# A change to a kernel

A Trainium2 kernel in Tile. Each change is traced through the code before it is run; then its result is given, and at the end why.

## The inputs

From the reference program:

~~~python
D_MODEL = 1024
BATCH = 1
SEQ = 512
DEPTH = 2
GRID_W = 64
CTX_LEN = 256
N_MIXERS = 3
EPS = 1e-6
N_HEADS = 16
N_KV_HEADS = 4
HEAD_DIM = D_MODEL // N_HEADS
Q_PER_KV = N_HEADS // N_KV_HEADS
QKV_DIM = (N_HEADS + 2 * N_KV_HEADS) * HEAD_DIM
ROPE_THETA = 10000.0
Q_BLOCK = 128
POOL_WINDOWS = (2, 4, 8, 16)
POOL_GROUP = D_MODEL // len(POOL_WINDOWS)
SSM_D_INNER = 2 * D_MODEL
SSM_HEAD_DIM = 64
SSM_HEADS = SSM_D_INNER // SSM_HEAD_DIM
SSM_GROUPS = 4
SSM_HPG = SSM_HEADS // SSM_GROUPS
SSM_STATE = 128
SSM_CONV = 4
SSM_CHUNK = 128
SSM_GN = SSM_GROUPS * SSM_STATE
SSM_CONV_DIM = SSM_D_INNER + 2 * SSM_GN
SSM_IN_DIM = SSM_D_INNER + SSM_CONV_DIM + 2 * SSM_HEADS
DT_MIN = 0.001
DT_MAX = 0.1
MOE_GROUPS = 4
MOE_EXPERTS_PER_GROUP = 8
MOE_EXPERTS = MOE_GROUPS * MOE_EXPERTS_PER_GROUP
MOE_TOPK = 2
MOE_HIDDEN = 512
MOE_BLOCK = 256
N_ATTN_LAYERS = (DEPTH + 2) // N_MIXERS
N_POOL_LAYERS = (DEPTH + 1) // N_MIXERS
N_SSM_LAYERS = DEPTH // N_MIXERS
~~~

The reference program's inputs, by name, type and shape:

~~~text
x: float32 [1, 512, 1024]
c: float32 [1, 1024]
ctx: float32 [1, 256, 1024]
c_ctx: float32 [1024]
w_ada: float32 [2, 1024, 6144]
b_ada: float32 [2, 6144]
norm_mix_g: float32 [2, 1024]
norm_ffn_g: float32 [2, 1024]
final_norm_g: float32 [1024]
attn_w_qkv: float32 [1, 1024, 1536]
attn_w_o: float32 [1, 1024, 1024]
attn_q_norm_g: float32 [1, 64]
attn_k_norm_g: float32 [1, 64]
pool_w: float32 [1, 4, 256, 256]
pool_scale: float32 [1, 1024]
ssm_w_in: float32 [0, 1024, 5184]
ssm_conv_w: float32 [0, 4, 3072]
ssm_conv_b: float32 [0, 3072]
ssm_dt_bias: float32 [0, 2, 32]
ssm_a_log: float32 [0, 2, 32]
ssm_d: float32 [0, 2, 32]
ssm_norm_g: float32 [0, 2048]
ssm_w_out: float32 [0, 2048, 1024]
moe_w_router_group: float32 [2, 1024, 4]
moe_w_router_expert: float32 [2, 1024, 32]
moe_w_gate_up: float32 [2, 32, 1024, 1024]
moe_w_down: float32 [2, 32, 512, 1024]
~~~

## The kernel

This version passes the check below. Parts that the changes do not touch are left out, as marked.

~~~python
from collections import deque
from contextlib import ExitStack
import numpy as np
import concourse.bass as bass
import concourse.tile as tile
from concourse import bacc, mybir
from concourse.bass import ds
from concourse.bass_utils import run_bass_kernel_spmd
F32 = mybir.dt.float32
F32R = mybir.dt.float32r
BF16 = mybir.dt.bfloat16
I32 = mybir.dt.int32
# ... lines 13 to 15 left out
PSUM = bass.MemoryType.PSUM
D = 1024
KD = D // 128
SEQ = 512
# ... lines 20 to 23 left out
HD = 64
# ... lines 25 to 28 left out
NE = 32
# ... lines 30 to 36 left out
EPS = 1e-6
BIG = 1e30
S8_SLOTS = 22
RING = 12
ADA_FIRST = 8
ADA_STEPS = (4, 4, 2, 2)
# ... lines 43 to 49 stand in the diff
for _n, _w in (("ident", 128), ("iota", SEQ), ("tcol", NT), ("w8", EPG), ("w4", NG),
               ("edge", 4 * 16), ("tri", 128), ("cos", NT * HD), ("sin", NT * HD)):
    _C[_n] = (_off, _off + _w)
    _off += _w
NCONST = _off
def make_consts():
    c = np.zeros((128, NCONST), np.float32)
# ... lines 57 to 80 left out
class Stream:
    def __init__(self, nc, pool):
        self.nc, self.pool = nc, pool
        self.todo, self.ready = deque(), deque()
        self.limit = 0
        self.out = 0
    def add(self, src, shape, key=None):
        self.todo.append((src, shape, key))
    def fill(self, limit=None):
        if limit is not None:
            self.limit = limit
        while self.todo and self.out < self.limit:
            src, shape, key = self.todo.popleft()
            t = self.pool.tile(shape, F32, tag="s8", name="wt")
            for z, part in enumerate(src if isinstance(src, list) else [src]):
                self.nc.sync.dma_start(t[:, z] if isinstance(src, list) else t, part)
            self.ready.append((key, t))
            self.out += 1
    def get(self, *key):
        while True:
# ... lines 101 to 104 left out
            self.fill(max(self.limit, self.out + 1))
    def done(self, n=1):
        self.out -= n
        self.fill()
def bcast_rows(ap, n):
    return bass.AP(tensor=ap.tensor, offset=ap.offset, ap=[[0, 128], [1, n]])
# ... lines 111 to 116 left out
class Banks:
    def __init__(self, pool, bufs, names=None):
        self.pool, self.bufs, self.names = pool, bufs, names or {}
    def tile(self, shape, dt, tag=None, name=None, bufs=None):
        tag = self.names.get(tag, tag)
        return self.pool.tile(shape, dt, tag=tag, name=name, bufs=self.bufs[tag])
class Fixed:
    def __init__(self, banks):
        self.tiles = {t: [banks.tile([128, 512], F32, tag=t, name="f" + t) for _ in range(n)] for t, n in banks.bufs.items()}
        self.n = dict.fromkeys(self.tiles, 0)
    def tile(self, shape, dt, tag=None, name=None, bufs=None):
        self.n[tag] += 1
        return self.tiles[tag][self.n[tag] % len(self.tiles[tag])]
class Kernel:
    def __init__(self, tc, a, out, stop=None):
        self.tc, self.nc, self.a, self.out, self.stop = tc, tc.nc, a, out, stop
    def build(self):
        tc, nc, a = self.tc, self.nc, self.a
        with ExitStack() as es:
            self.es = es
            pool = lambda s, name, bufs=1, **k: s.enter_context(tc.tile_pool(name=name, bufs=bufs, **k))
            self.pool = pool
            self.cp = pool(es, "const")
            self.dp = pool(es, "dram", space=bass.MemoryType.DRAM)
            self.sm = pool(es, "small", 2)
            self.s8 = pool(es, "s8", S8_SLOTS)
            es.enter_context(tc.manual_schedule())
            self.load_consts()
            self.plan_stream()
            with ExitStack() as sa:
                self.attention_layer(sa)
            with ExitStack() as sm:
                self.mp = pool(sm, "moe", 1)
# ... lines 150 to 159 stand in the diff
                if self.stop == "pool":
                    return self.dump_x()
                self.route()
                self.final(self.moe(1, self.prepare_final(), self.gained))
    def dump_x(self):
        for j in range(NT):
            self.nc.sync.dma_start(self.out[j * 128:(j + 1) * 128], self.x(j))
    def load_x(self):
        self.xt = [self.big([128, 2, D], F32, "x") for _ in range(2)]
        for j in range(NT):
            self.nc.sync.dma_start(self.x(j), self.a["x"][j * 128:(j + 1) * 128])
    def x(self, j):
        return self.xt[j // 2][:, j % 2]
    def load_consts(self):
# ... lines 174 to 180 left out
        self.xc = self.big([128, NC_, D], F32, "xc")
# ... lines 182 to 191 left out
        self.ones = cp.tile([128, 32], F32, name="ones")
        nc.vector.memset(self.ones, 1.0)
# ... lines 194 to 198 left out
    def gate_biases(self, i, queue):
        for h, m in enumerate((2, 5)):
            queue.dma_start(self.gates[64 * h:64 * h + 64].rearrange("(j c) n -> j c n", c=32)[:, 0],
                              self.a["b_ada"][i, m * D:(m + 1) * D].rearrange("(j n) -> j n", j=2))
# ... lines 203 to 205 left out
    def plan_stream(self):
        a = self.a
        st = self.st = Stream(self.nc, self.s8)
        def ada(i, b, ks=range(KD)):
            for k in ks:
                st.add(a["w_ada"][i][k * 128:(k + 1) * 128, b * 2048:(b + 1) * 2048], [128, 2048], ("ada", i, b, k))
        def qkv(n):
            for h in range(2):
                st.add(a["attn_w_qkv"][h * 512:(h + 1) * 512, n * 512:(n + 1) * 512].rearrange("(k p) n -> p k n", p=128),
# ... lines 215 to 222 left out
        def out(n, h):
            st.add(a["attn_w_o"][:, 4 * h:4 * h + 4, n * 512:(n + 1) * 512], [128, 4, 512], ("out", n, h))
# ... lines 225 to 232 left out
        def up(i, p):
            if p in ENDS:
                for k in range(KD):
                    st.add([rows2(a["moe_w_gate_up"][i, e], k // 2)[:, k % 2] for e in (2 * p, 2 * p + 1)], [128, 2, D])
                return
            for q in range(4):
                for e in (2 * p, 2 * p + 1):
                    st.add(rows2(a["moe_w_gate_up"][i, e], q), [128, 2, D])
        def down(i, p):
            if p == NPAIR - 1:
                for h in range(2):
                    for q in range(2):
                        st.add([rows2(a["moe_w_down"][i, e], q)[:, :, h * 512:(h + 1) * 512] for e in (2 * p, 2 * p + 1)],
                               [128, 2, 2, 512])
                return
            for q in range(2):
                for e in (2 * p, 2 * p + 1):
                    st.add(rows2(a["moe_w_down"][i, e], q), [128, 2, D])
# ... lines 251 to 270 left out
    def ada_part(self):
        nc = self.nc
        k, j = divmod(self.ada_k, 4)
        if j == 0:
            self.ada_w = self.st.get("ada", *self.ada_ib, k)
        nc.tensor.matmul(self.ada_ps[32 * j:32 * j + 32], self.cond[:, k], self.ada_w[:, j * 512:(j + 1) * 512],
                         start=(k == 0), stop=(k == KD - 1), tile_position=(0, 32 * j))
        if j == 3:
            self.st.done()
        self.ada_k += 1
        if self.ada_k == 4 * KD:
            self.ada_rows = self.sm.tile([128, 512], F32, name="ada_rows", bufs=1)
            nc.vector.tensor_copy(self.ada_rows, self.ada_ps)
    def ada_sums(self, i, b, other=()):
        nc = self.nc
        acc = self.big([128, 2048], F32, "acc")
        self.acc.append(acc)
        for k in range(KD):
            w = self.st.get("ada", i, b, k)
            for j in range(4):
                q = slice(j * 512, (j + 1) * 512)
                if k in other:
                    nc.scalar.activation(w[:, q] if k else acc[:, q], w[:, q], AF.Copy, scale=self.cond[:, k, 0:1])
                    if k:
                        nc.gpsimd.tensor_tensor(acc[:, q], acc[:, q], w[:, q], op=ALU.add)
                elif k == 0:
                    nc.vector.tensor_scalar(acc[:, q], w[:, q], self.cond[:, k, 0:1], None, op0=ALU.mult)
                else:
                    nc.vector.scalar_tensor_tensor(acc[:, q], w[:, q], self.cond[:, k, 0:1], acc[:, q], op0=ALU.mult, op1=ALU.add)
                if j == 3:
                    self.st.done()
                yield
    def ada_sums2(self, i, b):
        nc = self.nc
        acc = self.big([128, 2048], F32, "acc")
        self.acc.append(acc)
        for k in range(KD):
            w = self.st.get("ada", i, b, k)
            u, v = slice(0, ADA_CUT), slice(ADA_CUT, 2048)
            if k:
                nc.vector.scalar_tensor_tensor(acc[:, u], w[:, u], self.cond[:, k, 0:1], acc[:, u], op0=ALU.mult, op1=ALU.add)
                nc.scalar.activation(w[:, v], w[:, v], AF.Copy, scale=self.cond[:, k, 0:1])
                nc.gpsimd.tensor_tensor(acc[:, v], acc[:, v], w[:, v], op=ALU.add)
            else:
                nc.vector.tensor_scalar(acc[:, u], w[:, u], self.cond[:, k, 0:1], None, op0=ALU.mult)
                nc.scalar.activation(acc[:, v], w[:, v], AF.Copy, scale=self.cond[:, k, 0:1])
            self.st.done()
            yield
    def ada_total(self, i, b, no_dve=False):
        nc = self.nc
        p = self.bank("tr")
        acc = self.acc.popleft()
        for j in range(4):
            nc.tensor.matmul(p[32 * j:32 * j + 32], self.ones, acc[:, j * 512:(j + 1) * 512], start=True, stop=True,
                             tile_position=(0, 32 * j))
        rows = self.sm.tile([128, 512], F32, name="ada_rows", bufs=1)
        (nc.scalar.copy if no_dve else nc.vector.tensor_copy)(rows, p)
        return lambda: self.ada_place(i, b, rows, no_dve=no_dve)
    def ada_some(self, n):
        for _ in range(n):
# ... lines 331 to 370 left out
    def row_bcast(self, bank, m, g, eng=None):
        nc = self.nc
        for h in range(2):
            j = (0 if m == 2 else 2) + h
            p = bank("tr")
            nc.tensor.matmul(p, self.ident[:, 32 * j:32 * j + 1].to_broadcast([128, 128]), self.gates, start=True, stop=True)
            (nc.scalar.copy if eng is nc.scalar else nc.vector.tensor_copy)(g[:, h * 512:(h + 1) * 512], p)
    def rstd_steps(self, r, ss, first, name):
        nc, sm, n = self.nc, self.sm, r.shape[1]
# ... lines 380 to 389 left out
    def rstd_of(self, ss, n, d, name, fill=None):
        nc, sm = self.nc, self.sm
        v = sm.tile([128, n], F32, name=name + "v")
        nc.vector.tensor_scalar(v, ss, 1.0 / d, EPS, op0=ALU.mult, op1=ALU.add)
        r = sm.tile([128, n], F32, name=name + "r")
        nc.scalar.activation(r, v, AF.Sqrt)
        if fill:
            fill()
        nc.vector.reciprocal(r, r)
        t = sm.tile([128, n], F32, name=name + "t")
        nc.vector.tensor_mul(t, r, r)
        nc.vector.tensor_mul(t, t, v)
        nc.vector.tensor_scalar(t, t, -0.5, 1.5, op0=ALU.mult, op1=ALU.add)
        nc.vector.tensor_mul(r, r, t)
        return r
    def sumsq(self, xs, outs):
        nc = self.nc
        ss = self.sm.tile([128, len(xs)], F32, name="ss")
# ... lines 408 to 415 left out
        return self.s8.tile(shape, dt, tag="s8", name=name)
    def split(self, w, hi, lo, eng=None):
        self.nc.scalar.activation(hi, w, AF.Copy)
        (eng or self.nc.vector).tensor_tensor(lo, w, hi.bitcast(F32), op=ALU.subtract)
    def weight_parts(self, *key, engs=(None,)):
        whl, steps = {}, []
        def step(h, k):
            if k == 0:
                w = self.st.get(*key, h)
                for part in range(2):
                    whl[part, h] = self.big([128, 4, 512], F32R, "whl")
                whl[h] = w
            self.split(whl[h][:, k], whl[0, h][:, k], whl[1, h][:, k], engs[k % len(engs)])
            if k == 3:
                self.st.done()
        return whl, deque(lambda h=h, k=k: step(h, k) for h in range(2) for k in range(4))
# ... lines 432 to 451 left out
    def project(self, s1):
        nc, a, st, pool, sm, ps, ps3 = self.nc, self.a, self.st, self.pool, self.sm, self.ps, self.ps3
# ... lines 454 to 468 left out
        st.limit = 3
# ... lines 470 to 490 left out
        js = (4, 5)
        ss = sm.tile([128, 2], F32, name="ss2")
# ... lines 493 to 509 left out
        def h_make(cond, k):
            tg = f"q{k % 3 + 1}"
            h32 = tp.tile([128, 512], F32, tag=tg, bufs=2, name="h32")
            if cond == 0:
# ... lines 514 to 516 left out
                hi, lo = (hT[z, k // 4][:, k % 4] for z in range(2))
            else:
                hi, lo = (hT[z, 2][:, k:k + 2].rearrange("p k t -> p (k t)") for z in range(2))
# ... lines 520 to 527 left out
        for _ in range(4 * KD):
            self.ada_part()
        whl, work = self.weight_parts("qkv", 2, engs=(nc.vector, nc.gpsimd))
        js = range(NT)
        ss = sm.tile([128, NT], F32, name="ss4")
        for _ in range(4):
            work.popleft()()
        self.ada_end()
        for part in range(2):
# ... lines 537 to 548 left out
        def product(ch, j, whl, half=None):
            p = self.ps3.tile([128, 512], F32, tag="mm", name="pmm")
            if j < NT:
                self.matmul3(p, lambda z, k: hT[z, k // 4][:, k % 4, j * 128:(j + 1) * 128], whl, half=half)
            else:
                self.matmul3(p, lambda z, k: hT[z, 2][:, k, (j - NT) * 128:(j - NT + 1) * 128], whl, half=half)
            return p
        def turned(ch, j, p, meanwhile):
# ... lines 557 to 565 left out
            ss = sm.tile([128, nh], F32, name=f"ssh{nh}")
# ... lines 567 to 573 left out
            q2 = tp.tile([128, 8, HD], F32, name="q2", bufs=2)[:, :nh]
# ... lines 575 to 577 left out
            q3 = tp.tile([128, 8, HD], F32, name="q3", bufs=2)[:, :nh]
            nc.vector.tensor_tensor(q3, q1, tab[:, 0, j][:, None, :].to_broadcast([128, nh, HD]), op=ALU.mult)
            return ch, j, q3, q2
        def parted(ch, j, q3, q2, eng=nc.vector):
            if q2 is not None:
                q = q3 if eng is nc.vector else rest[:, 128:128 + 8 * HD].rearrange("p (h d) -> p h d", d=HD)
                eng.tensor_tensor(q, q3, q2, op=ALU.add)
                q3 = q
            hl = ap.tile([128, 8, 2, HD], F32R, name="hl")
            if eng is nc.gpsimd:
                eng.tensor_copy(hl[:, :, 0], q3)
                eng.tensor_tensor(hl[:, :, 1], q3, hl[:, :, 0].bitcast(F32), op=ALU.subtract)
            elif ch < 2:
                self.split(q3, hl[:, :, 0], hl[:, :, 1])
            else:
                self.split(q3[:, :, None, :].to_broadcast([128, NKV, 2, HD]), hl[:, :NKV], hl[:, NKV:])
            return ch, j, hl
        def place(ch, j, hl):
            tok = slice(j * 128, (j + 1) * 128)
            if self.kT is None:
                self.kT = [self.big([128, 2, NKEY], F32R, "kT") for _ in range(4)]
            if ch < 2 and j == 0:
                self.qT[ch] = [self.big([128, 4, SEQ], F32R, "qT") for _ in range(2)]
            for h4 in range(2):
                pt = self.ps3.tile([128, 512], F32R, tag="tr", name="pqt")
                for h in range(4):
                    nc.tensor.transpose(pt[:, h * 128:(h + 1) * 128], hl[:, 4 * h4 + h].rearrange("p a d -> p (a d)"), ident_r)
                if ch < 2:
                    later.append((self.qT[ch][h4][:, :, tok], pt.rearrange("p (h t) -> p h t", h=4)))
                else:
                    for kp in range(2):
                        later.append((self.kT[2 * kp + h4][:, :, tok],
                                      pt[:, kp * 256:(kp + 1) * 256].rearrange("p (h t) -> p h t", h=2)))
        later = []
        def placed():
            while later:
                nc.scalar.activation(*later.pop(0), AF.Copy)
# ... lines 615 to 628 left out
        def others(n, work):
            def meanwhile():
                if n - 2 in P2:
                    P3[n - 2] = parted(*P2.pop(n - 2))
                if work:
                    work.popleft()()
# ... lines 635 to 638 left out
            if work:
                work.popleft()()
            while P3:
                place(*P3.pop(min(P3)))
# ... lines 643 to 647 left out
        work = deque()
        for n, (ch, j) in enumerate(seq):
            if n in (0, 6, 10):
                while work:
                    work.popleft()()
                whl, (nxt, work) = whl if n == 0 else nxt, self.weight_parts("qkv", 0 if n == 0 else 1) if n < 10 else (None, deque())
            half = {1: lambda: chunks((3, 4, 5), range(3))}.get(n)
            P1[n] = ch, j, product(ch, j, whl, half)
# ... lines 656 to 660 left out
            others(n, work if n != 1 else None)
        N = len(seq)
# ... lines 663 to 665 left out
        hl = parted(*P2.pop(N - 1), nc.gpsimd)
        self.last = lambda: (place(*hl), placed())
        nc.scalar.activation(sm.tile([128, 1], F32, name="warm", bufs=1), self.ones[:, 0:1], AF.Exp)
        self.ada_some(ADA_FIRST)
    def attend(self):
        nc, st, sm, ps, ps3 = self.nc, self.st, self.sm, self.ps, self.ps3
# ... lines 672 to 674 left out
        def scores(n):
            kp, qt, gp, kvl = steps[n]
            P[n] = self.pp.tile([128, 2, NKEY], F32, name="P")
            for g in range(2):
                s = S[n, g] = ps3.tile([128, 1024], F32, tag="S", name="S")
                for n0, n1 in ((0, 512), (512, NKEY)):
                    for part in range(2):
                        nc.tensor.matmul(s[:, n0:n1], self.qT[kp][kvl][:, 2 * gp + g, qt * 128:(qt + 1) * 128],
                                         self.kT[2 * kp + part][:, kvl, n0:n1], start=(part == 0), stop=(part == 1))
                m = mx[n, g] = sm.tile([128, 1], F32, name="mx", bufs=4)
                nc.vector.tensor_reduce(m, s[:, :NKEY], axis=AX, op=ALU.max, negate=True)
        def expo(n):
            _, _, gp, kvl = steps[n]
            if n % 4 == 0:
                total[n // 4] = sm.tile([128, 4, 2], F32, name="total")
# ... lines 690 to 701 left out
        def values(n, cs):
            kp, qt, gp, _ = steps[n]
# ... lines 704 to 710 left out
            if gp == 1 and cs[-1] == NK - 1:
                over.append(n // 4)
        def divided(q):
            kp, qt = divmod(q, NT)
            hl = self.ohl[kp, qt // 2][:, :, :, qt % 2 * 128:(qt % 2 + 1) * 128]
            t = R.pop(q)
            nc.vector.tensor_tensor(t[:, 0], o.pop(q), t[:, 1], op=ALU.mult)
            self.split(t[:, 0].rearrange("p (g t) -> p g t", g=4), hl[:, 0], hl[:, 1], nc.gpsimd)
        def inverse(q):
            s = total.pop(q)
            nc.vector.reciprocal(s, s)
            t = self.ap.tile([128, 2, 512], F32, tag="hl", name="on") if q < 7 else self.pp.tile([128, 2, NKEY], F32, name="P")[:, :, :512]
# ... lines 723 to 726 left out
            r = ps.tile([128, 512], F32, tag=("ada", "o")[q % 2], name="r")
            for g in range(4):
                nc.tensor.transpose(r[:, g * 128:(g + 1) * 128], t[:, 0, g * 128:(g + 1) * 128], self.ident)
            nc.scalar.copy(t[:, 1], r)
        self.ssh = [sm.tile([128, NT], F32, name=f"ssx{h}", bufs=1) for h in range(2)]
        def half_square(j):
# ... lines 733 to 739 stand in the diff
                if n % 8 == 0:
                    self.ohl[n // 16, n // 8 % 2] = self.big([128, 2, 4, SEQ // 2], F32R, "ohl")
                scores(n)
            if n % 4 == 0 and 0 < n <= N:
                inverse(n // 4 - 1)
            if 0 < n <= N:
# ... lines 746 to 748 left out
            if n < N:
                expo(n)
                for _ in range(int(n not in ADA_REST) if n < 24 else 1 + n % 2):
                    next(sums[n // 12])
# ... lines 753 to 767 left out
            if n == N - 9:
                w1, work = self.weight_parts("out", 0, engs=(nc.gpsimd,))
            if N - 9 < n < N:
                st.limit = 2
                work.popleft()()
            if n in ADA_TOTALS:
                place = self.ada_total(*ADA_TOTALS[n])
# ... lines 775 to 782 stand in the diff
            if n == N - 3:
# ... lines 784 to 800 stand in the diff
        self.w2, self.sums = w2, sums[2]
    def norm_attended(self):
        nc, st, sm, mp, pm, w2 = self.nc, self.st, self.sm, self.mp, self.pm, self.w2
        self.norm_begin()
        self.route_begin()
        r, t = [], {}
        n = 0
        def turn(j, h):
            nonlocal n
            p = self.bank("tr")
            for k in range(4):
                nc.tensor.transpose(p[:, k * 128:(k + 1) * 128], self.x(j)[:, (4 * h + k) * 128:(4 * h + k + 1) * 128], self.ident)
            t[j, h] = mp.tile([128, 512], F32, tag="scat" if n % 3 else "aT", name="xT", bufs=2 if n % 3 else 1)
            n += 1
            nc.scalar.copy(t[j, h], p)
        def add(j, p):
            sl = slice(512, 1024)
            u = mp.tile([128, 512], F32, name="act")
            nc.vector.tensor_mul(u, p, self.gw[:, 0, sl])
# ... lines 820 to 839 stand in the diff
        def product(j, ks, p):
# ... lines 841 to 910 stand in the diff
        p = self.ps3.tile([128, 512], F32, tag="S", name="po")
        self.matmul3(p, lambda z, k: self.ohl[k // 4, j // 2][:, z, k % 4, j % 2 * 128:(j % 2 + 1) * 128], whl)
        return p
    def out_add(self, n, j, p):
        nc = self.nc
# ... lines 916 to 922 stand in the diff
        p = self.bank("tr")
        self.wr = lambda k: dst[:, k * (NG + NE):k * (NG + NE) + 128]
        for k in range(KD):
            nc.tensor.matmul(p[:, :128], B[:, k:k + 1].to_broadcast([128, 128]), self.wr(k), start=(k == 0), stop=(k == KD - 1))
        m = p[:, 128:128 + 2 * KD].rearrange("p (z q k) -> p z k q", z=2, k=2)
# ... lines 928 to 934 left out
        self.bw = self.sm.tile([128, NG + NE], F32, name="bw", bufs=1)
# ... lines 936 to 938 left out
    def norm_begin(self):
        self.parts = [[], []]
        self.L = self.sm.tile([128, NT, NG + NE], F32, name="L", bufs=1)
        self.lg = self.bank("lg")
    def norm_high(self, j, r):
        if j % 2 == 0:
            for z in range(2):
                self.parts[z].append(self.big([128, 2, D], F32R, "xnp"))
        hi, lo = (self.parts[z][j // 2][:, j % 2] for z in range(2))
        self.nc.scalar.activation(in_two(hi), by_two(self.x(j)), AF.Copy, scale=r)
        return hi, lo
    def norm_low(self, j, r, hi, lo, k):
        self.nc.vector.scalar_tensor_tensor(in_two(lo)[:, :, k], by_two(self.x(j))[:, :, k], r, in_two(hi.bitcast(F32))[:, :, k],
                                            op0=ALU.mult, op1=ALU.subtract)
    def split_norm(self, j, r, y=None):
        nc = self.nc
        hi, lo = self.norm_high(j, r)
        if y is None:
            for k in range(2):
                self.norm_low(j, r, hi, lo, k)
        else:
            nc.scalar.activation(in_two(y), by_two(self.x(j)), AF.Copy, scale=r)
            nc.gpsimd.tensor_tensor(lo, y, hi.bitcast(F32), op=ALU.subtract)
# ... lines 962 to 982 left out
    def choose(self, js):
        v = self.nc.vector
        n = js.stop - js.start
        b = lambda z, m: z.unsqueeze(len(z.shape)).to_broadcast(list(z.shape) + [m])
        L, og, both, le = self.L[:, js], self.og[:, js], self.both[:, js], self.le[:, js]
        def first(oh, src, best, order, m):
# ... lines 989 to 993 left out
            s = self.best[:, js]
# ... lines 995 to 997 left out
        v.tensor_reduce(self.m4[:, js], G, axis=AX, op=ALU.max)
        first(og, G, self.m4[:, js], self.w4, NG)
# ... lines 1000 to 1002 left out
        for c in range(2):
            top, oh8 = self.top[c][:, js], self.oh8[c][:, js]
            v.tensor_reduce(top, le, axis=AX, op=ALU.max)
            first(oh8, le, top, self.w8, EPG)
            if c == 0:
                v.scalar_tensor_tensor(le, oh8, -BIG, le, op0=ALU.mult, op1=ALU.add)
        two = self.two[:, js]
        v.tensor_add(two, self.oh8[0][:, js], self.oh8[1][:, js])
        self.spread(self.M, two, js)
    def spread(self, to, of, js):
        n = js.stop - js.start
        self.nc.vector.tensor_tensor(to[:, js].rearrange("p j (g e) -> p j g e", g=NG),
                                     of[:, :, None, :].to_broadcast([128, n, NG, EPG]),
                                     self.og[:, js].unsqueeze(3).to_broadcast([128, n, NG, EPG]), op=ALU.mult)
    def rank(self, js):
        nc, pr = self.nc, self.pr
        for j in js:
# ... lines 1020 to 1022 left out
        q = slice(js.start, js.stop)
        flat = lambda z: z.rearrange("p a b -> p (a b)")
        nc.vector.scalar_tensor_tensor(flat(self.rk[:, q]), pr[:, js.start * NE:js.stop * NE], 1.0, flat(self.M[:, q]), op0=ALU.add,
                                       op1=ALU.mult)
    def fullest_of(self):
        nc, pr = self.nc, self.pr
# ... lines 1029 to 1034 stand in the diff
        self.route_begin()
# ... lines 1036 to 1041 stand in the diff
        G, top = self.L[:, :, 0:NG], self.top
        pg = t([NT, NG], "pg")
        v.tensor_tensor(pg, G, self.m4[:, :, None].to_broadcast([128, NT, NG]), op=ALU.subtract)
        nc.scalar.activation(pg, pg, AF.Exp)
        gate = t([NT], "gate")
        v.tensor_reduce(gate, pg, axis=AX, op=ALU.add)
# ... lines 1048 to 1061 left out
    def slots(self):
# ... lines 1063 to 1066 left out
        yield
        pw = pm.tile([128, 512], F32, tag="c", name="pw")
        tmp = t([NT, NE], "tmp")
        for c in range(2):
# ... lines 1071 to 1073 left out
            ro = mp.tile([128, NT, 128], F32R, tag="scat", name="ro", bufs=2)
# ... lines 1075 to 1079 left out
            yield
# ... lines 1081 to 1083 left out
        sl = t([3, NE], "sl")
        v.tensor_copy(sl.rearrange("p a b -> p (a b)"), pw[:, :3 * NE])
        self.sinv, self.sw = t([NPAIR], "sinv"), t([NPAIR], "sw")
        for e in range(2):
            q = slice(64 * e, 64 * e + 64)
            v.tensor_copy(self.sinv[q], sl[q, 0, e::2])
            v.tensor_tensor(self.sw[q], sl[q, 1, e::2], sl[q, 2, e::2], op=ALU.add)
    def gather(self, i, k, OH, n, xe):
        nc, pm = self.nc, self.pm
        p = pm.tile([128, 512], F32, tag="t" if k % 2 else "ga", name="pga")
        z = 0
        for j in range(NT):
            for part in range(2):
                nc.tensor.matmul(p[:, :n], self.parts[part][j // 2][:, j % 2, k * 128:(k + 1) * 128], OH[:, j], start=(z == 0),
                                 stop=(z == 2 * NT - 1))
                z += 1
        self.modulated(i, k, p[:, :n], xe)
    def modulated(self, i, k, p, xe):
        nc = self.nc
        A, B = self.AB2[i][:, :KD], self.AB2[i][:, KD:]
        if k % 2:
            nc.vector.tensor_scalar(xe, p, A[:, k:k + 1], B[:, k:k + 1], op0=ALU.mult, op1=ALU.add)
        else:
            nc.scalar.activation(xe, p, AF.Identity, bias=B[:, k:k + 1], scale=A[:, k:k + 1])
    def up(self, xe, off, weights, after=lambda k: None):
# ... lines 1109 to 1111 left out
        for k in range(KD):
            w = weights(k)
            for h, p in enumerate((pg, pu)):
                for e in range(2):
                    nc.tensor.matmul(p[64 * e:64 * e + 64], xe(k)[:, off + 64 * e:off + 64 * e + 64],
# ... lines 1117 to 1130 left out
    def down(self, aT, weights, w, gf, after=lambda k: None):
        nc, mp, pm = self.nc, self.mp, self.pm
        py = [pm.tile([128, 512], F32, tag="y", name="py") for _ in range(2)]
# ... lines 1134 to 1140 left out
        y = self.big([128, 2, D], F32R, "y")
# ... lines 1142 to 1151 left out
    def scatter(self, inv):
        P = self.mp.tile([128, SEQ], F32R, name="scat", bufs=2)
        self.nc.vector.tensor_scalar(P, self.iota, inv, None, op0=ALU.is_equal)
        return P
    def combine(self, P, y, h, tags=("c",)):
        nc, pm = self.nc, self.pm
        def unit(j):
            p = pm.tile([128, 512], F32, tag=tags[j % len(tags)], name="pc")
            for part in range(2):
                nc.tensor.matmul(p, P[:, j * 128:(j + 1) * 128], y[:, part], start=(part == 0), stop=(part == 1))
# ... lines 1162 to 1164 left out
    def last_down(self, aT, w, gf, inv, after):
        nc, mp, pm, st = self.nc, self.mp, self.pm, self.st
        ss = [self.sm.tile([128, NT], F32, name=f"sq{h}") for h in range(2)]
        P = self.scatter(inv)
        py = [pm.tile([128, 512], F32, tag="y", name="py") for _ in range(2)]
        y = [self.big([128, 2, 512], F32R, "y") for _ in range(2)]
        def products(h, q):
            wd = st.get()
# ... lines 1173 to 1176 left out
            st.done()
# ... lines 1178 to 1180 left out
        def added(h, then=None):
            ps = [pm.tile([128, 512], F32, tag=t, name="pc") for t in ("c", "g", "c", "u")]
            for part in range(2):
                for j in range(NT):
                    nc.tensor.matmul(ps[j], P[:, j * 128:(j + 1) * 128], y[h][:, part], start=(part == 0), stop=(part == 1))
            for j in range(NT):
                xs = self.x(j)[:, h * 512:(h + 1) * 512]
                nc.vector.tensor_add(xs, xs, ps[j])
                nc.scalar.activation(mp.tile([128, 512], F32, name="act"), xs, AF.Square, accum_out=ss[h][:, j:j + 1])
                if then:
                    then(j)
# ... lines 1192 to 1199 left out
        nc.vector.tensor_scalar(ss[0], ss[0], 1.0 / D, EPS, op0=ALU.mult, op1=ALU.add)
        r = [self.sm.tile([128, 2], F32, name=f"nr{z}") for z in range(2)]
        steps = [self.rstd_steps(r[z], ss[1][:, 2 * z:2 * z + 2], ss[0][:, 2 * z:2 * z + 2], f"n{z}") for z in range(2)]
        def then(j):
            if j == 2:
                next(steps[0])
        added(1, then)
        def norms():
            next(steps[0])
            next(steps[1])
            for z in range(2):
                if z:
                    next(steps[1])
                for j in range(2):
                    yield 2 * z + j, r[z][:, j:j + 1]
        return norms()
    def overflow(self, i, gf):
        nc, tc, mp, a = self.nc, self.tc, self.mp, self.a
        rko = mp.tile([128, NT, NE], F32, name="r_tmp")
        banks, self.pm = self.pm, Fixed(self.pm)
        pm = self.pm
        wts = self.big([128, 2, D], F32, "wo")
        nc.vector.tensor_copy(rko, self.rk)
        n = nc.values_load(self.fullest[0:1, 0:1], min_val=0, max_val=SEQ, skip_runtime_bounds_check_because="a count of tokens")
        with tc.For_i(CAP, n, CAP):
            nc.vector.tensor_scalar(rko, rko, -float(CAP), None, op0=ALU.add)
            whl = self.shares()
            with tc.For_i(0, NPAIR, 1) as p:
# ... lines 1228 to 1237 left out
                OH = mp.tile([128, NT, 128], F32R, tag="scat", name="OHo", bufs=2)
                for j in range(NT):
                    nc.vector.tensor_tensor(OH[:, j].rearrange("p (e s) -> p e s", e=2),
# ... lines 1241 to 1243 left out
                for j in range(NT):
                    nc.tensor.matmul(pw[:, 0:8], OH[:, j], wp[:, j], start=(j == 0), stop=(j == NT - 1))
# ... lines 1246 to 1251 left out
                xe = self.fw[:, 1].rearrange("p (k n) -> p k n", k=KD)
                for k in range(KD):
                    self.gather(i, k, OH, 128, xe[:, k])
# ... lines 1255 to 1258 left out
                act = self.up(lambda k: xe[:, k], 0, lambda k: load("moe_w_gate_up", k))
# ... lines 1260 to 1264 left out
        self.pm = banks
    def one_hot_tile(self, OH, g, j):
        self.nc.vector.tensor_tensor(OH[:, j].rearrange("p (e s) -> p e s", e=4),
                                     self.iota[:, None, 0:CAP].to_broadcast([128, 4, CAP]),
                                     self.rk[:, j, 4 * g:4 * g + 4, None].to_broadcast([128, 4, CAP]), op=ALU.is_equal)
    def one_hot(self, g):
        OH = self.mp.tile([128, NT, 256], F32R, name="OH")
# ... lines 1272 to 1278 stand in the diff
        def gather(g, k):
            if k == 0:
                xe[g] = self.big([128, KD, 256], F32, "xe")
            self.gather(i, k, OH[g], 256, xe[g][:, k])
        self.overflow(i, gf)
        early = self.slots()
        st.fill(RING + 2)
        hold, comb = {}, []
        def up_weights(p, k):
            if p in ENDS:
                t = st.get()
                return t[:, 0], t[:, 1]
            if k % 2 == 0:
                hold[0] = [st.get(), st.get()]
            return hold[0][0][:, k % 2], hold[0][1][:, k % 2]
        def down_weights(k):
            if k % 2 == 0:
                hold[0] = [st.get(), st.get()]
            return hold[0][0][:, k % 2], hold[0][1][:, k % 2]
# ... lines 1298 to 1303 stand in the diff
                st.done(2)
        for k in range(KD if first is None else 0):
            gather(0, k)
        st.limit -= 2
        for p in range(NPAIR):
            g = p // 2
            if p % 2 == 0 and p + 2 < NPAIR:
                OH[g + 1] = self.one_hot(g + 1)
            act = self.up(lambda k: xe[g][:, k], p % 2 * 128, lambda k: up_weights(p, k), after=lambda k: used(p, k))
            for _ in early:
                pass
            turns = [lambda k=k: gather(g + 1, k) for k in range(p % 2 * 4, p % 2 * 4 + 4)] if g + 1 < NPAIR // 2 else []
            for n in range(3):
# ... lines 1317 to 1326 left out
            if p in (NPAIR - 3, NPAIR - 2):
                next(late, None)
            w, inv = self.sw[:, p:p + 1], self.sinv[:, p:p + 1]
            if p == NPAIR - 1:
                nc.scalar.activation(self.sm.tile([128, 1], F32, name="warm", bufs=1), self.rk[:, 0, 0:1], AF.Sqrt)
                return self.last_down(aT, w, gf, inv, then)
            y = self.down(aT, down_weights, w, gf, lambda k: k % 2 and st.done(2))
            P = self.scatter(inv)
            comb = [unit for h in range(2) for unit in self.combine(P, y[h], h)]
    def prepare_pool(self):
        nc, a = self.nc, self.a
        gw = self.gw = self.big([128, 2, D], F32, "gw")
        pw = self.pw = self.big([128, 8, 256], F32, "pw")
        nc.sync.dma_start(gw[:, 1, :NWR], a["w_router"][1])
        self.row_load("pool_scale", lambda h: gw[32 * h:32 * h + 1, 0, :512])
        nc.sync.dma_start(pw, a["pool_w"].rearrange("g (k p) n -> p (g k) n", p=128))
        yield
        for h in range(2):
            row = self.gates[32 * h:32 * h + 1]
            nc.gpsimd.tensor_tensor(row, row, gw[32 * h:32 * h + 1, 0, :512], op=ALU.mult)
        self.row_bcast(self.bank, 2, gw[:, 0])
        for g in range(4):
            nc.gpsimd.tensor_tensor(pw[:, 2 * g:2 * g + 2], pw[:, 2 * g:2 * g + 2],
                                    gw[:, 0, None, g * 256:(g + 1) * 256].to_broadcast([128, 2, 256]), op=ALU.mult)
    def scaled(self, norms, outs):
        nc = self.nc
        engs = nc.vector, None, nc.vector, nc.gpsimd
        for j, r in norms:
            if engs[j] is None:
                nc.scalar.activation(outs[j], self.x(j), AF.Copy, scale=r)
            else:
                engs[j].tensor_scalar(outs[j], self.x(j), r, 0.0, op0=ALU.mult, op1=ALU.add)
    def pool_layer(self, norms):
        nc, mp, pm, st, sm, pw = self.nc, self.mp, self.pm, self.st, self.sm, self.pw
        xn = [self.big([128, 2, D], F32, "xn") for _ in range(2)]
        xnj = [xn[j // 2][:, j % 2] for j in range(NT)]
        self.ada_begin(pm, 1, 2, "ga")
        def ada(n):
            for _ in range(4 * n):
                self.ada_part()
        ada(1)
        self.scaled(norms, xnj)
        PAD = 16
# ... lines 1370 to 1381 left out
        def sums(k, ab, eng):
# ... lines 1383 to 1385 left out
            w, lo, hi = 2, 1, SEQ + 2 * PAD
            while w < WINDOWS[g]:
                o = w // 2
                eng.tensor_tensor(other[:, lo + o:hi - o], c[:, lo:hi - 2 * o], c[:, lo + 2 * o:hi], op=ALU.add)
                c, other, w, lo, hi = other, c, 2 * w, lo + o, hi - o
# ... lines 1391 to 1398 left out
        def project(g):
            ps = []
            for jj in range(2):
# ... lines 1402 to 1406 left out
                ps.append(p)
            return g, ps
        ss = sm.tile([128, NT, 4], F32, name="ss16")
        def added(g, ps):
            q = slice(g * 256, (g + 1) * 256)
            for jj in range(2):
                xs = self.xt[jj][:, :, q]
                nc.vector.tensor_add(xs, xs, ps[jj])
                for j in (2 * jj, 2 * jj + 1):
                    junk = mp.tile([128, 256], F32, name="act")
                    nc.scalar.activation(junk, self.x(j)[:, q], AF.Square, accum_out=ss[:, j, g:g + 1])
        xT = []
        def turn(k, tag, eng):
            if not xT:
                xT.extend(self.big([128, 4, 512], F32, "xT") for _ in range(2))
# ... lines 1422 to 1424 left out
            (nc.scalar.copy if eng is nc.scalar else nc.vector.tensor_copy)(xT[k // 4][:, k % 4], p)
# ... lines 1426 to 1434 left out
        sums(7, ab[7], nc.gpsimd)
        sums(5, ab[5], nc.gpsimd)
        for k in (0, 1):
            sums(k, ab[k], nc.vector)
# ... lines 1439 to 1443 left out
        sums(3, ab[3], nc.gpsimd)
        sums(6, ab[6], nc.vector)
# ... lines 1446 to 1451 left out
        sums(4, ab[4], nc.vector)
# ... lines 1453 to 1456 left out
        sums(2, ab[2], nc.vector)
# ... lines 1458 to 1466 left out
        self.router(1, self.gw[:, 1])
# ... lines 1468 to 1475 left out
        nc.vector.tensor_reduce(st4, ss, axis=AX, op=ALU.add)
# ... lines 1477 to 1491 left out
        self.fw = self.gw
# ... lines 1493 to 1542 left out
~~~

## The check

Each version is built for the chip and then run in the instruction-level simulator with its race detector on. The run must end, and the outputs must be finite and agree with the reference within bounds. A version can fail by a data race, a semaphore race, a deadlock, NaN or inf, wrong values, a read of memory that it has not written, or a refusal by the build. The simulator fills memory that was never written with NaN and refuses most reads of bytes that still belong to an earlier tile. Tile gives a tile its slot at its first write; tiles of one tag take their slots in the order in which the code first writes them, while other ready work may be reordered; a deadlock over slots is found when the kernel is built.

## Change 1, to the kernel above

~~~diff
--- before.py
+++ after.py
@@ -43,7 +43,7 @@
 ADA_REST = (0, 1, 4, 8, 12, 16, 19, 23)
 ADA_TOTALS = {12: (0, 2), 24: (1, 0)}
 ADA_CUT = 1024
-ADA_LAST = (0, 4, 8, 8)
+ADA_LAST = (2, 1, 5, 6, 6, 0, 0)
 ENDS = 0, NPAIR - 1
 _C = {}
 _off = 0
@@ -150,10 +150,10 @@
                 self.pm = Banks(pool(sm, "psmoe", 1, space=PSUM),
                                 {"g": 1, "u": 1, "t": 1, "y": 2, "ga": 1, "c": 2}, {"tr": "y", "lg": "ga"})
                 self.bank = lambda tag: self.pm.tile([128, 512], F32, tag=tag, name="pb")
-                xe = self.norm_attended()
+                xe, later = self.norm_attended()
                 if self.stop == "attn":
                     return self.dump_x()
-                norms = self.moe(0, self.prepare_pool(), first=xe)
+                norms = self.moe(0, self.prepare_pool(), first=xe, later=later)
                 if self.stop == "moe0":
                     return self.dump_x()
                 self.pool_layer(norms)
@@ -733,7 +733,7 @@
             o = self.ap.tile([128, 2, 512], F32, tag="hl", name="ot")
             nc.scalar.activation(o[:, 0], self.x(j)[:, :512], AF.Square, accum_out=self.ssh[0][:, j:j + 1])
         N = len(steps)
-        sums = self.ada_sums2(0, 2), self.ada_sums2(1, 0), self.ada_sums(1, 1, (1, 7))
+        sums = self.ada_sums2(0, 2), self.ada_sums2(1, 0), self.ada_sums(1, 1, (1,))
         out = {}
         for n in range(N + 3):
             if n < N:
@@ -775,8 +775,8 @@
             if n - 1 in ADA_TOTALS:
                 place()
             if n == N - 6:
-                self.row = self.dp.tile([2, 512], F32, name="row")
-                for h in range(2):
+                self.row = self.dp.tile([4, 512], F32, name="row")
+                for h in range(4):
                     nc.sync.dma_start(self.row[h:h + 1], self.gates[32 * h:32 * h + 1])
             if n == N - 4:
                 self.prepare_out()
@@ -784,17 +784,18 @@
                 self.prepare_route()
             if n == N - 1:
                 self.load_x()
-                w2, work = self.weight_parts("out", 1, engs=(nc.gpsimd,))
+                w2, work = self.weight_parts("out", 1)
             if n >= N - 1:
                 out[n - N + 1] = self.out_product(n - N + 1, w1)
             if n >= N:
                 self.out_add(0, n - N, out.pop(n - N))
                 half_square(n - N)
-                for _ in range(3):
+                for _ in range(4):
                     if work:
                         work.popleft()()
                 for _ in range(ADA_LAST[n - N]):
                     next(sums[2])
+        nc.scalar.activation(sm.tile([128, 1], F32, name="warm", bufs=1), self.ones[:, 0:1], AF.Sqrt)
         st.fill(8)
         self.out_add(0, 3, out.pop(3))
         half_square(3)
@@ -820,20 +821,21 @@
             nc.vector.tensor_tensor(self.x(j)[:, sl], self.x(j)[:, sl], u, op=ALU.add)
             u = mp.tile([128, 512], F32, name="act")
             nc.scalar.activation(u, self.x(j)[:, sl], AF.Square, accum_out=self.ssh[1][:, j:j + 1])
-        def norm(j):
+        def norm(j, fill=None):
             ss = sm.tile([128, 1], F32, name="ss1")
             nc.vector.tensor_add(ss, self.ssh[0][:, j:j + 1], self.ssh[1][:, j:j + 1])
-            r.append(self.rstd_of(ss, 1, D, f"n1{j}"))
+            r.append(self.rstd_of(ss, 1, D, f"n1{j}", fill))
         OH = mp.tile([128, NT, 256], F32R, name="OH")
-        banks = {}
+        banks, hl = {}, {}
+        low = lambda j, k: self.norm_low(j, r[j], *hl[j], k)
         def zeros(k, tag):
             banks[k] = pm.tile([128, 512], F32, tag=tag, name="pga")
             nc.tensor.matmul(banks[k], self.tri_b[:, 0:1].to_broadcast([128, 128]), self.ones_b[:, 0:1].to_broadcast([128, 512]),
                              start=True, stop=False)
-        def gather(k, js):
+        def gather(k, js, parts=range(2)):
             for z in range(2):
                 for j in js:
-                    for part in range(2):
+                    for part in parts:
                         nc.tensor.matmul(banks[k][:, z * 256:(z + 1) * 256],
                                          self.parts[part][j // 2][:, j % 2, (k + z) * 128:(k + z + 1) * 128], OH[:, j], start=False,
                                          stop=(z == 1 and j == NT - 1 and part == 1))
@@ -841,70 +843,80 @@
             self.matmul3(p, lambda z, k: self.ohl[k // 4, j // 2][:, z, k % 4, j % 2 * 128:(j % 2 + 1) * 128], w2, ks)
         for j in range(NT):
             p = pm.tile([128, 512], F32, tag="gu"[j % 2], name="po")
-            product(j, range(KD // 2), p)
+            cut = 4 if j == 1 else 3
+            product(j, range(cut), p)
             if j:
                 turn(j - 1, 1)
                 for h in range(2):
                     self.logits(j - 1, h, t.pop((j - 1, h)))
             turn(j, 0)
             if j:
+                hl[j - 1] = self.norm_high(j - 1, r[j - 1])
                 self.add_shift(j - 1, r[j - 1])
-                hl = self.norm_high(j - 1, r[j - 1])
             if j > 1:
                 self.choose(slice(0, 2) if j == 2 else slice(2, 3))
-            product(j, range(KD // 2, KD), p)
+            product(j, range(cut, KD), p)
             add(j, p)
             if j == 1:
                 st.fill(10)
             if j < NT - 1:
-                norm(j)
+                norm(j, (lambda: low(j - 1, 0)) if j else None)
                 if j:
-                    for k in range(2):
-                        self.norm_low(j - 1, r[j - 1], *hl, k)
-            if j == 0:
-                for _ in range(ADA_LAST[3]):
-                    next(self.sums)
+                    low(j - 1, 1)
+            for _ in range(ADA_LAST[3 + j]):
+                next(self.sums)
         st.fill(12)
+        self.fw = self.gw
+        self.row_spread(1, self.fw[:, 0])
         self.rank(range(3))
         self.logits(3, 0, t.pop((3, 0)))
+        zeros(4, "c")
+        zeros(6, "c")
         turn(3, 1)
-        norm(3)
-        for z in range(3):
+        for z in range(2):
             self.one_hot_tile(OH, 0, z)
-        for k in range(2):
-            self.norm_low(2, r[2], *hl, k)
-        zeros(4, "c")
-        gather(4, range(3))
+        norm(3, lambda: low(2, 0))
+        gather(4, range(2))
         self.logits(3, 1, t.pop((3, 1)))
+        hl[3] = self.norm_high(3, r[3])
+        low(2, 1)
+        self.one_hot_tile(OH, 0, 2)
         self.add_shift(3, r[3])
-        hi, lo = self.norm_high(3, r[3])
         self.choose(slice(3, 4))
-        zeros(6, "c")
         zeros(0, "g")
         zeros(2, "u")
         for k in (6, 0, 2):
-            gather(k, range(3))
-        self.fw = self.gw
-        self.row_bcast(self.bank, 5, self.fw[:, 0], nc.scalar)
-        self.norm_low(3, r[3], hi, lo, 0)
+            gather(k, range(2))
+        for k in (4, 6, 0, 2):
+            gather(k, range(2, 3))
+        low(3, 0)
         self.rank(range(3, 4))
         self.one_hot_tile(OH, 0, 3)
-        self.norm_low(3, r[3], hi, lo, 1)
         self.fullest_of()
+        place = self.ada_total(1, 1, True)
+        low(3, 1)
+        self.spread_two()
         xe = self.big([128, KD, 256], F32, "xe")
         for k in range(0, KD, 2):
-            gather(k, range(3, 4))
+            gather(k, range(3, 4), (0,))
+        for k in range(0, KD, 2):
+            gather(k, range(3, 4), (1,))
             for z in range(2):
                 self.modulated(0, k + z, banks[k][:, z * 256:(z + 1) * 256], xe[:, k + z])
-        self.gate_biases(1, nc.scalar)
-        self.ada_total(1, 1, True)()
-        return xe
+        def later():
+            self.gate_biases(1, nc.scalar)
+            yield
+            place()
+            yield
+        return xe, later()
     def bank(self, tag):
         return self.ps3.tile([128, 512], F32, tag=tag, name="pb")
     def prepare_out(self):
         self.gw = self.big([128, 2, D], F32, "gw")
-        self.nc.sync.dma_start(self.gw[:, 0], bass.AP(tensor=self.row.tensor, offset=self.row.offset, ap=[[0, 128], [1, D]]))
+        self.row_spread(0, self.gw[:, 0])
         self.nc.sync.dma_start(self.gw[:, 1, :NWR], self.a["w_router"][0])
+    def row_spread(self, n, to):
+        self.nc.sync.dma_start(to, bass.AP(tensor=self.row.tensor, offset=self.row.offset + n * D, ap=[[0, 128], [1, D]]))
     def prepare_route(self):
         self.router(0, self.gw[:, 1])
     def out_product(self, j, whl):
@@ -916,7 +928,7 @@
         sl = slice(n * 512, (n + 1) * 512)
         t = self.ap.tile([128, 2, 512], F32, tag="hl", name="ot")[:, 0]
         nc.vector.tensor_mul(t, p, self.gw[:, 0, sl])
-        nc.gpsimd.tensor_tensor(self.x(j)[:, sl], self.x(j)[:, sl], t, op=ALU.add)
+        nc.vector.tensor_tensor(self.x(j)[:, sl], self.x(j)[:, sl], t, op=ALU.add)
     def router(self, i, dst):
         nc = self.nc
         A, B = self.AB[i, 4, 0], self.AB[i, 3, 0]
@@ -1029,6 +1041,7 @@
         for z in range(NT):
             nc.tensor.matmul(pr[:, NT * NE:(NT + 1) * NE], self.ones_b, self.M[:, z], start=(z == 0), stop=(z == NT - 1))
         nc.vector.tensor_reduce(self.fullest, pr[:, NT * NE:(NT + 1) * NE], axis=AX, op=ALU.max)
+    def spread_two(self):
         for c in range(2):
             self.spread(self.oh[c], self.oh8[c], slice(0, NT))
     def route(self):
@@ -1036,6 +1049,7 @@
         self.choose(slice(0, NT))
         self.rank(range(NT))
         self.fullest_of()
+        self.spread_two()
     def shares(self):
         nc, mp, v = self.nc, self.mp, self.nc.vector
         t = lambda shape, name, dt=F32: mp.tile([128] + shape, dt, name="r_" + name)
@@ -1272,7 +1286,7 @@
         for j in range(NT):
             self.one_hot_tile(OH, g, j)
         return OH
-    def moe(self, i, late, then=lambda: None, first=None):
+    def moe(self, i, late, then=lambda: None, first=None, later=iter(())):
         nc, st = self.nc, self.st
         gf = self.fw[:, 0]
         xe, OH = ({0: first}, {}) if first is not None else ({}, {0: self.one_hot(0)})
@@ -1298,6 +1312,8 @@
         def used(p, k):
             if p == 0:
                 next(early, None)
+                if k in (4, 6):
+                    next(later, None)
             if p in ENDS:
                 st.done()
             elif k % 2:
~~~

### Trace

1. Diff by hunk.
   - `ADA_LAST` becomes 7 entries, and `ada_sums(1, 1, (1,))` puts k=7 on VectorE.
   - `norm_attended` returns `xe, later`, and `moe` gains `later`.
   - The DRAM tile `row` grows to [4,512], filled from gates rows 0, 32, 64, 96.
   - `w2` uses VectorE, four work items per trip. A `warm` Sqrt is added.
   - `norm` takes a fill and `hl` becomes a dict. `gather` takes `parts`. The product cut is 3 (4 for j=1).
   - `zeros(4/6,"c")` move up. `low`, `norm_high`, gathers and `ada_total` are reordered.
   - `row_bcast(5)` becomes `row_spread(1)`.
   - `out_add` adds on VectorE. `spread_two` leaves `fullest_of`. `used` advances `later` at k 4 and 6.

2. Is the ada generator advanced exactly as often as it yields? It yields 8*4 = 32 times. For n = 24..31, `1 + n % 2` gives 12. The new list gives 2+1+5 in the loop (n-N = 0,1,2) and 6+6+0+0 at indices 3..6, so 20. 12+20 = 32. The old list also gave 20. After the 32nd `next`, k=7 j=3 has run and `st.done()` was called, so `acc` is complete after j=1, before `ada_total(1, 1, True)`.

3. Stream order. Gets run out(1,0), ada k=3, out(1,1), ada k=4 onward, where both out halves used to precede k=3. `get` takes a key and may fill one more; its matching lines are left out. After out(1,0) is done, a limit of 2 allows two outstanding tiles, so a search by key finds either order. Work is 8 items, and 4+4 at n=N and N+1 empties it before `w2` is used.

4. Row content. `gate_biases` puts m=2 at partitions 0 and 32 and m=5 at 64 and 96. The four DMAs place these as rows 0..3, so `offset + n*D` with n=1 is element 1024, the start of row 2, and [[0,128],[1,1024]] covers rows 2 and 3. Is m=5 final at n=N-6? There are two kp of 16 steps, so N=32 and the DMA is at n=26. Block (0,2) holds columns 4096..6143, m=4 and 5, and its `place()` runs at n=13. Layer-1 biases enter gates only in `later`. The in-bounds source is complete.

5. `row_spread(1, self.fw[:, 0])` overwrites `gw[:,0]`, which `add(j)` reads through j=3. The DMA is written after the loop, and Tile orders the write after those reads. `gw[:,1]`, the router weights, is untouched. The layer-0 `gf` then reads this DMA's data through the tracked tile.

6. The norm pipeline. j=1: `hl[0]` is set, then `norm(1, low(0,0))`, whose fill runs before `r.append` but needs only r[0], then `low(0,1)`. j=2 does the same with tile 1. j=3: `hl[2]` is set. Afterwards `norm(3, low(2,0))`, then `hl[3]` with r[3] present, `low(2,1)`, `low(3,0)`, `low(3,1)`. The lambda's j is read at once. `gather(4, range(2))` follows one-hots 0,1 and both halves of lo 0,1. The `range(2,3)` gathers follow `low(2,1)` and one-hot 2. The part-0 gather of j=3 needs hi(3), and the part-1 gather follows `low(3,1)`. Every operand has a writer above its read.

7. PSUM. `zeros` starts each bank over all 512 columns on 128 partitions; every later matmul has start=False. The Trainium skill says such a matmul adds where the written bit is set, and no other start hits those banks between, since each holds a live tile. Banks: k=4,6 take both "c"; 0 and 2 take "g" and "u", whose last `po` is read by `add(3)`. "tr" maps to "y" and "lg" to "ga", so `turn`, logits and `ada_total` avoid "c". The stop falls on z=1, j=3, part 1, in the second pass, and `modulated` reads after it. Eight banks in total, unchanged.

8. s8 slots, 22. After the loop: x 2, gw 1, ohl 4, w2 4, acc 1 = 12, plus stream 8 = 20. j=1: hi(0) makes 21 and lo(0) 22, but product(1) has by then released two ohl tiles; `fill(10)` keeps the total at 22. j=3 with cut=3: does hi(2) fit? x 2, gw 1, ohl 2, w2 4, acc 1, parts 2 = 12, plus stream 10 = 22, so hi(2) has to wait. With the old cut of 4, product(3, k=0..3) had already freed `ohl[0,1]` and two w2 tiles.

9. Is that wait a cycle? The release is product(3, range(3,8)). Its k=3 matmuls finish h=0 of w2 and `ohl[0,1]`. Its operands are ohl, w2 and an already held "u" bank. On PE, `turn(2,1)`, the logits of tile 2 and `turn(3,0)` precede it, and their ScalarE copies are written before `norm_high(2)`. It takes no s8 slot and reads nothing of hi(2). `add_shift` is left out, though its arguments (j, r) do not include hi. lo(2) is first written later, by `low(2,0)`. Three slots come free for hi(2) and lo(2). So ScalarE stalls briefly and the wait is met.

10. Later s8: `fill(12)` gives x 2, gw 1, parts 4, acc 1, stream 12 = 20. xe makes 21, acc goes after `ada_total`, and `wo` brings it to 21. It fits.

11. `later`: the first `next` issues the layer-1 biases, the second `place()`, both at p=0. `rows` stays in its single `ada_rows` slot until then, with no other printed request between. `prepare_pool`'s gate use comes at `p in (NPAIR - 3, NPAIR - 2)`, after `place()`. The "tr" banks `ada_place` may want are "y", free until `down`. `used` tests odd k elsewhere, so it is called per k; the call itself is left out. `return xe, later()` passes a generator object.

12. Engines and the rest. `out_add` on VectorE takes two SBUF inputs. The `warm` tile keeps its shape and tag, and `ones` is written in `load_consts`. `route` now calls `spread_two`, and `norm_attended` calls it before `moe` runs `slots`, so `oh` has its writer in both layers.

13. Weighing: no certain fault appears. The riskiest place is hi(2) asking for a 23rd slot at j=3, closed by `product(j, range(cut, KD), p)`, which needs nothing from it. Next is reading `row` for m=5, closed by the n=13 placement. Hidden lines in `get` and `add_shift` leave some doubt, mainly over a deadlock. The forecast is a pass.

Verdict before the run: it passes the check (chance of passing: 71 in 100).

### Result

The version passed the check.

## Why change 1 passed

A near version deadlocked:

~~~text
DeadlockException: Deadlock detected!
Tile wo_3720 (needed by I-3729, BassTileLoopBlock from kernel.py::1238) is waiting for a slot of tag 's8' of pool 's8' (bufs=22); only 21 of that tag's slots are held (by acc_2566, gw_2809, wt_3198, wt_3201, wt_3204, wt_3207, wt_3210, wt_3300, wt_3361, wt_3364, wt_3383, wt_3389, wt_3552, wt_3554, x_2988, x_2989, xe_3686, xnp_3340, xnp_3341, xnp_3511, xnp_3512), but this control-flow block can't start until as many are free as its body uses.
If the tiles on a line above must be live at the same time, raise bufs= for their tag or give some of them another tag.
  line 1556, in kernel: nc = program(a)
[cut]
~~~

From that version to this one:

~~~diff
--- before.py
+++ after.py
@@ -894,4 +894,5 @@
         self.one_hot_tile(OH, 0, 3)
         self.fullest_of()
+        place = self.ada_total(1, 1, True)
         low(3, 1)
         self.spread_two()
@@ -905,5 +906,4 @@
         def later():
             self.gate_biases(1, nc.scalar)
-            place = self.ada_total(1, 1, True)
             yield
             place()
@@ -1297,5 +1297,5 @@
         self.overflow(i, gf)
         early = self.slots()
-        st.fill(RING + 2 - (first is not None))
+        st.fill(RING + 2)
         hold, comb = {}, []
         def up_weights(p, k):
@@ -1321,5 +1321,5 @@
         for k in range(KD if first is None else 0):
             gather(0, k)
-        st.limit = RING
+        st.limit -= 2
         for p in range(NPAIR):
             g = p // 2
~~~

The deciding place is the s8 pool as `overflow` opens its loop. `place = self.ada_total(1, 1, True)` stands before `self.spread_two()`, so its four matmuls, the last readers of `acc`, are written before `self.overflow(i, gf)`. They let `acc` go: 12 stream tiles, two `x`, `gw`, four `xnp` and `xe` make 20 of 22 held, leaving two for the loop.

The near version called `ada_total` inside `later`, before its first `yield`, so it ran at the first resume. `used` resumes `later` only in the pair loop, which follows `overflow`. `acc_2566` was therefore still held: the message lists 21 tiles, and `wo_3720` waited although one slot was free. The rule comes from the message: a control-flow block cannot start until as many slots are free as its body uses, here for the tiles that do not hold one yet. The body thus wants more than `wo`; likely the second is a `y` written by `down`, since the loop's lines are partly left out.

In the passing kernel before the change, `self.ada_total(1, 1, True)()` ran before `return xe`, so `acc` was gone by then as well. Deferring only `place()` keeps that protection, because `place()` needs `rows` and not `acc`.

On a chip. No chip run of this version is shown, and a pass in the simulator leaves that open.

The trace in hindsight. The forecast was right. Step 10 decided it, with "acc goes after `ada_total`", but stopped one slot short: it added only `wo` and never asked what else the loop block takes. Its 20, 21 and 21 recount correctly, and the near version's message confirms 21 with `acc` still held. Step 9's argument that hi(2)'s wait is met is settled by the pass, as are the key search in `get` in step 3 and the unseen `add_shift`. Steps 3, 9 and 11 rested partly on left-out lines: `get`, `add_shift`, and the call of `used`.

To carry over. When a tile's last reader is moved past a dynamic loop, count the pool's held slots at the loop's entry against all the further slots its body uses, not only the first tile it requests.
